# A change to a kernel

A Trainium2 kernel in raw Bass. Each change is traced through the code before it is run; then its result is given, and at the end why.

## The inputs

From the reference program:

~~~python
D_MODEL = 1024
BATCH = 1
SEQ = 1024
DEPTH = 2
N_MEM = 256
EPS = 1e-6
MLA_HEADS = 8
MLA_NOPE = 64
MLA_ROPE = 32
MLA_V = 64
MLA_Q_RANK = 256
MLA_KV_RANK = 128
ROPE_THETA = 10000.0
Q_BLOCK = 128
SSM_HEADS = 4
SSM_HEADDIM = 64
SSM_INNER = SSM_HEADS * SSM_HEADDIM
SSM_GROUPS = 2
SSM_STATE = 64
SSM_CONV = 4
SSM_CHUNK = 128
SSM_XBC = SSM_INNER + 2 * SSM_GROUPS * SSM_STATE
LRU_WIDTH = 256
LRU_BLOCKS = 4
LRU_BLOCK = LRU_WIDTH // LRU_BLOCKS
LRU_CONV = 4
LRU_C = 8.0
MEM_HEADS = 4
MEM_HEAD_DIM = D_MODEL // MEM_HEADS
D_FF = 4 * D_MODEL
MLA_OUT = MLA_HEADS * MLA_V
MIX_WIDTH = MLA_OUT + SSM_INNER + LRU_WIDTH
IN_SPLITS = (
    MLA_Q_RANK,
    MLA_KV_RANK,
    MLA_ROPE,
    SSM_INNER,
    SSM_INNER,
    SSM_GROUPS * SSM_STATE,
    SSM_GROUPS * SSM_STATE,
    SSM_HEADS,
    LRU_WIDTH,
    LRU_WIDTH,
)
D_IN_PROJ = sum(IN_SPLITS)
kernel_name = "hymba_mla_ssd_rglru_trunk"
~~~

The reference program's inputs, by name, type and shape:

~~~text
x: float32 [1, 1024, 1024]
mem: float32 [1, 256, 1024]
positions: int32 [1, 1024]
mix_norm_g: float32 [2, 1024]
w_in: float32 [2, 1024, 1700]
mla_q_norm_g: float32 [2, 256]
mla_kv_norm_g: float32 [2, 128]
mla_w_uq: float32 [2, 256, 768]
mla_w_ukv: float32 [2, 128, 1024]
mla_out_g: float32 [2, 512]
ssm_conv_w: float32 [2, 4, 512]
ssm_conv_b: float32 [2, 512]
ssm_dt_bias: float32 [2, 4]
ssm_a_log: float32 [2, 4]
ssm_d: float32 [2, 4]
ssm_norm_g: float32 [2, 256]
lru_conv_w: float32 [2, 4, 256]
lru_conv_b: float32 [2, 256]
lru_w_a: float32 [2, 4, 64, 64]
lru_b_a: float32 [2, 4, 64]
lru_w_i: float32 [2, 4, 64, 64]
lru_b_i: float32 [2, 4, 64]
lru_lambda: float32 [2, 256]
lru_out_g: float32 [2, 256]
w_out: float32 [2, 1024, 1024]
xattn_norm_g: float32 [2, 1024]
mem_norm_g: float32 [2, 1024]
w_mq: float32 [2, 1024, 1024]
w_mk: float32 [2, 1024, 1024]
w_mv: float32 [2, 1024, 1024]
w_mo: float32 [2, 1024, 1024]
mlp_norm_g: float32 [2, 1024]
w_mlp1: float32 [2, 1024, 4096]
w_mlp2: float32 [2, 4096, 1024]
final_norm_g: float32 [1024]
~~~

## The kernel

This version passes the check below. Parts that the changes do not touch are left out, as marked.

~~~python
from contextlib import ExitStack
import numpy as np
import concourse.bass as bass
from concourse import mybir
F32 = mybir.dt.float32
F32R = mybir.dt.float32r
I32 = mybir.dt.int32
ALU = mybir.AluOpType
ACT = mybir.ActivationFunctionType
AX = mybir.AxisListType
P = 128
DEPTH = 2
T = 1024
HT = 512
NBLK = T // P
D = 1024
DC = D // P
NMEM = 256
EPS = 1e-6
HEADS, NOPE, ROPE, DV = 8, 64, 32, 64
DQ = NOPE + ROPE
QR, KVR = 256, 128
SH, SP_, SN, SG = 4, 64, 64, 2
SI = SH * SP_
LW = 256
# ... lines 26 to 55 left out
TWO_PI = (6.28125, 0.0019350051879882812, 3.019916e-07)
class Chain:
    def __init__(self, eng, sem):
        self.eng, self.sem, self.n = eng, sem, 0
# ... lines 60 to 66 left out
def trunk(nc, xT, memT, posb, ropec, small, final_g, wt, wv, wh, lruw, outT):
    ctx = ExitStack()
    base = 16512
    K = 1024
    def at(name, offset, shape, dt=F32):
        return nc.alloc_sbuf_tensor_at(name, shape, dt, offset=base + offset, align_bytes=4)
    def sem(name):
        return ctx.enter_context(nc.semaphore(name))
    with ctx:
        A, B, RAW = 32 * K, 96 * K, 160 * K
# ... lines 77 to 79 left out
        CST = G2 + 8256
        x = at("x", 0, [P, DC, T])
        hA = at("hA", A, [P, 2, DC, T], F32R)
        hB = at("hB", B, [P, 2, DC, T], F32R)
        hm = at("hm", A, [P, 2, FFB // P, T], F32R)
        qT = [at("qT0", A, [P, T]), at("qT1", B + 24 * K, [P, T])]
        kT = [at("kT0", A + 4 * K, [P, T]), at("kT1", B + 28 * K, [P, T])]
        q_tmp = at("q_tmp", A + 8 * K, [P, T])
        chunk = at("chunk", A + 12 * K, [P, 4, P])
        v_tok = at("v_tok", A + 16 * K, [P, NBLK, HEADS * DV])
        y_mla = at("y_mla", A + 32 * K, [P, NBLK, HEADS * DV])
        prob = at("prob", A + 48 * K, [P, 2, T])
# ... lines 92 to 96 left out
        gt_s = at("gt_s", B + 32 * K, [P, 2, T])
# ... lines 98 to 111 left out
        sq = at("sq", G1 + 8 * K, [P, T])
# ... lines 113 to 122 left out
        cos_s = at("cos_s", G2, [P, T])
        sin_s = at("sin_s", G2 + 4 * K, [P, T])
        mem_s = at("mem_s", G2, [P, DC, NMEM])
        xprob = at("xprob", G2, [P, 2, XH, NMEM])
        ident = at("ident", CST, [P, P])
# ... lines 128 to 130 left out
        state = at("state", CST + 2048, [P, 2, SP_])
        sm = at("sm", CST + 2560, [P, NSM])
        o = CST + 2560 + 4 * NSM
        dtt = at("dtt", o, [P, NBLK, SH])
        att = at("att", o + 128, [P, NBLK, SH])
# ... lines 136 to 139 left out
        mx = at("mx", o + 340, [P, 2, 4])
        nmx = at("nmx", o + 372, [P, 2, 4])
        rsum = at("rsum", o + 404, [P, 2, 4])
        rinv = at("rinv", o + 436, [P, 2, 4])
        aneg = at("aneg", o + 468, [P, SH])
        spt = at("spt", o + 484, [P, 2, 2])
        epsc = at("epsc", o + 500, [P, 1])
# ... lines 147 to 178 stand in the diff
                pool.memset(epsc[:, :], EPS)
                for m in (tri_le, tri_gt, future):
                    pool.memset(m[:, :], 1.0)
                pool.memset(ident[:, :], 0.0).then_inc(cst, 1)
                pool.wait_ge(cst, 1)
                pool.affine_select(out=ident[:, :], in_=ident[:, :], compare_op=ALU.not_equal, fill=1.0,
# ... lines 185 to 187 left out
                pool.affine_select(out=tri_gt[:, :], in_=tri_gt[:, :], compare_op=ALU.is_gt, fill=0.0,
                                   base=0, pattern=[[-1, P]], channel_multiplier=1)
                pool.affine_select(out=future[:, :], in_=future[:, :], compare_op=ALU.is_gt, fill=0.0,
                                   base=0, pattern=[[1, P]], channel_multiplier=-1).then_inc(cst, 1)
# ... lines 192 to 233 stand in the diff
                pe.wait_ge(p_sum, 1)
                for b in range(2):
                    last = pe.matmul(ps[:, 0, b:b + 1], msq[:, 0, b * P:(b + 1) * P], ones[:, 0:1], start=True, stop=True)
                last.then_inc(p_mm, 1)
                pe.wait_ge(p_sum, 2)
                for b in range(2):
                    last = pe.matmul(ps[:, 1, b * P:(b + 1) * P], rcol[:, b:b + 1].to_broadcast([P, P]), ident[:, :],
                                     start=True, stop=True)
                last.then_inc(p_mm, 1)
        first = sem("layer_first")
        ld_small, ld_wv, ld_wh, ld_lru, ld_rope, ld_mem = (
            sem(n) for n in ("ld_small", "ld_wv", "ld_wh", "ld_lru", "ld_rope", "ld_mem"))
        raw_ready = [sem(f"raw_ready{i}") for i in range(2)]
        raw_free = [sem(f"raw_free{i}") for i in range(2)]
        w_ready = [sem(f"w_ready{i}") for i in range(2)]
        t_ready = [sem(f"t_ready{i}") for i in range(2)]
        t_free = [sem(f"t_free{i}") for i in range(2)]
        chv, cha = sem("chain_v"), sem("chain_a")
        h_hi, h_lo = sem("h_hi"), sem("h_lo")
        sum_ready, col_ready, root_ready, rcol_ready, bc_ready, bc_done = (
            sem(n) for n in ("sum_ready", "col_ready", "root_ready", "rcol_ready", "bc_ready", "bc_done"))
        sq_ready, sq_used = sem("sq_ready"), sem("sq_used")
        sp_a, sp_v = sem("softplus_a"), sem("softplus_v")
        act_done = sem("act_done")
        conv_done = sem("conv_done")
        gate_ps, gate_done, lru_a, lru_v, lru_xr = (sem(n) for n in ("gate_ps", "gate_done", "lru_a", "lru_v", "lru_xr"))
        dt_ps, prep = sem("dt_ps"), sem("prep")
        v_ps, v_done = sem("v_ps"), sem("v_done")
        q_ps, k_ps, q_act, q_dve, k_act = (sem(n) for n in ("q_ps", "k_ps", "q_act", "q_dve", "k_act"))
        s_ps, s_max, s_exp, pt_ps, pt_sb, o_ps, o_done = (
            sem(n) for n in ("s_ps", "s_max", "s_exp", "pt_ps", "pt_sb", "o_ps", "o_done"))
# ... lines 265 to 271 stand in the diff
            sem(n) for n in ("xs_ps", "xs_max", "xs_exp", "xp_n", "xpt_ps", "xpt_sb", "xo_ps", "xo_hi", "xo_lo"))
        hm_t, hm_sq, hm_hi, hm_lo, hm_used = (sem(n) for n in ("hm_t", "hm_sq", "hm_hi", "hm_lo", "hm_used"))
        last_sem = sem("layer_last")
        SCALE = 1.0 / float(np.sqrt(DQ))
        XSCALE = 1.0 / float(np.sqrt(XD))
        N_MIX, N_CQ, N_CKV, N_LRU, N_SSM0, N_SSM1, N_XA, N_MLP = range(8)
        def g(name, i=0, n=1):
            return sm[:, SM[name] + i:SM[name] + i + n]
        def stat(t, i):
            return t[:, (i // 4) % 2, i % 4:i % 4 + 1]
        with nc.Fori(0, DEPTH) as layer:
            with nc.Block() as block:
                @block.sync
                def _(sp):
                    sp.dma_start(sm[:, :], small[layer, :, :]).then_inc(ld_small, 16)
                    def load_pair(i, tile):
                        for s in range(2):
                            sp.wait_ge(raw_free[s], i + 1)
                            sp.dma_start(raw[:, s, :], wt[layer, tile + s, :, :]).then_inc(raw_ready[s], 16)
                    load_pair(0, 0)
                    sp.dma_start(lw_s[:, :, :, :], lruw[layer, :, :, :, :]).then_inc(ld_lru, 16)
                    sp.dma_start(wv_s[:, :], wv[layer, :, :]).then_inc(ld_wv, 16)
                    with sp.Fori(1, R_OUT) as i:
# ... lines 295 to 302 stand in the diff
                        sp.wait_ge(k_ps, h * 2)
                        sp.dma_start(wh_s[:, :], wh[layer, h, :, :]).then_inc(ld_wh, 16)
                    sp.wait_ge(k_ps, 2 * HEADS)
                    sp.dma_start(wh_s[:, :], wh[layer, HEADS - 1, :, :]).then_inc(ld_wh, 16)
                    sp.wait_ge(q_dve, 3 * (HEADS + 1))
                    sp.dma_start(mem_s[:, :, :], memn_d).then_inc(ld_mem, 16)
# ... lines 309 to 311 left out
                def _(pool):
                    for s in range(2):
                        pool.sem_inc(raw_free[s], 1)
                    def split(r, s, used, n):
# ... lines 316 to 323 left out
                        pool.sem_inc(raw_free[s], 1)
# ... lines 325 to 358 left out
                def _(pe):
# ... lines 360 to 374 left out
                    def pair(r, u, rhs, cols=T, hooks=None):
                        for s in range(2):
                            pe.wait_ge(w_ready[s], r * 2 + 2)
                            pe.wait_ge(t_free[s], u + 1)
                            tile3(s, s, rhs, cols=cols, hooks=hooks if s == 0 else None).then_inc(t_ready[s], 1)
                    def of(h):
                        return lambda part, k, c, n: h[:, part, k, c:c + n]
                    def stats(i, src):
                        pe.wait_ge(sum_ready, i + 1)
                        if i:
                            pe.wait_ge(bc_done, i)
                        for b in range(NBLK):
                            last = pe.matmul(ps[:, 7, b:b + 1], src[:, b * P:(b + 1) * P], ones[:, 0:1], start=True, stop=True)
                        last.then_inc(col_ready, 1)
                        pe.wait_ge(rcol_ready, i + 1)
                        for b in range(NBLK):
                            last = pe.matmul(ps[:, 4 + b // 4, (b % 4) * P:(b % 4 + 1) * P],
                                             rcol[:, b:b + 1].to_broadcast([P, P]), ident[:, :], start=True, stop=True)
                        last.then_inc(bc_ready, 1)
                    def lru_gates(ch):
                        pe.wait_ge(lru_xr, ch + 1)
                        if ch == 0:
                            pe.wait_ge(bc_done, N_CKV + 1)
# ... lines 398 to 409 left out
                    stats(N_MIX, ss)
                    with pe.Fori(1, 3) as i:
                        pair(i, i, of(hA))
                    stats(N_CQ, sq)
                    stats(N_CKV, lr[:, 1, :])
                    pair(3, 3, of(hA))
# ... lines 416 to 429 stand in the diff
                    for b in range(NBLK):
                        if b >= 4:
                            pe.wait_ge(v_done, b - 3)
# ... lines 433 to 439 stand in the diff
                        for k in range(2):
                            last = pe.matmul(ps[:, 7, :], wq[:, k, :], cq_s[:, k, half * HT:(half + 1) * HT],
                                             start=(k == 0), stop=(k == 1))
                        last.then_inc(q_ps, 1)
                    def q_read(head, n):
                        pe.wait_ge(q_act, head * 2 + n)
                        pe.wait_ge(q_dve, head * 3 + n)
# ... lines 447 to 449 left out
                    def side(i, h):
# ... lines 451 to 473 left out
                        elif i == 6:
                            pe.wait_ge(m_exp, h * 2 + 2)
                            pe.wait_ge(m_ck, h + 1)
                            pe.matmul(ps[:, 7, 0:P], chunk[0:SN, 2, :], chunk[0:SN, 3, :],
                                      start=True, stop=True).then_inc(m_row, 1)
# ... lines 479 to 488 stand in the diff
                                rows = slice(gr * SN, (gr + 1) * SN)
                                for hh in range(2):
                                    dst = ps[hh * SP_:(hh + 1) * SP_, 7, gr * P:(gr + 1) * P]
                                    pe.matmul(dst, xd[:, 2 * gr + hh, :], sw[:, gr, hh, :], start=True, stop=False)
                                    pe.matmul(dst, state[rows, hh, :], ce[rows, hh, :], start=False, stop=True)
                                    last = pe.matmul(ps[rows, 7, 2 * P + hh * SP_:2 * P + (hh + 1) * SP_], bd[:, gr, hh, :],
                                                     xd[:, 2 * gr + hh, :], start=True, stop=True)
                                if gr == 0:
# ... lines 497 to 502 stand in the diff
                            w = min(4, i + 1 - j) * P
                            last = pe.matmul(ps[:, 2 * (m % 2) + j // 4, 0:w], qT[par][0:DQ, i * P:(i + 1) * P],
                                             kT[par][0:DQ, j * P:j * P + w], start=True, stop=True)
# ... lines 506 to 513 left out
                    def output(m, n, h):
                        pe.wait_ge(pt_sb, n + 1)
                        pe.wait_ge(o_done, n)
# ... lines 517 to 530 left out
                    pe.wait_ge(q_dve, 3)
                    scores(0)
                    with pe.Fori(0, HEADS // 2) as hp:
                        for m in range(2 * NBLK):
                            i, h, n = m % NBLK, hp * 2 + m // NBLK, hp * 16 + m
                            if i == NBLK - 1:
# ... lines 537 to 548 stand in the diff
                    pe.wait_ge(m_fin, HEADS)
                    stats(N_SSM0, sq)
                    stats(N_SSM1, ss)
                    pe.wait_ge(mix_v, NBLK)
# ... lines 553 to 634 left out
                    with pe.Fori(0, NFB) as b:
# ... lines 636 to 647 left out
                        pe.sem_inc(hm_used, 1)
                @block.scalar
                def _(act):
                    link = Chain(act, cha)
                    def softplus_a(i, v, e, l):
                        act.wait_ge(sp_v, 2 * i + 1)
                        link(act.activation(e, v, ACT.Abs))
                        link(act.activation(e, e, ACT.Exp, scale=-1.0))
                        act.activation(l, e, ACT.Ln, bias=ones[:, 0:1]).then_inc(sp_a, 1)
                    def root_of(i, width):
                        act.wait_ge(col_ready, i + 1)
                        act.activation(root[:, :], ps[:, 7, 0:8], ACT.Sqrt, bias=epsc[:, 0:1], scale=1.0 / width)\
                            .then_inc(root_ready, 1)
                    def keep_rstd(i):
# ... lines 662 to 667 stand in the diff
                        if k >= 1:
                            act.wait_ge(sq_used, k)
                        act.activation(sq[:, :], x[:, k, :], ACT.Square).then_inc(sq_ready, 1)
                    link(act.activation(aneg[:, :], g("a_log", 0, SH), ACT.Exp))
                    softplus_a(0, spt[:, 0, :], spt[:, 1, :], c8[:, 0, :])
                    root_of(N_MIX, D)
# ... lines 674 to 679 stand in the diff
                    def lru_act(ch):
                        for gate in range(2):
                            act.wait_ge(gate_ps, 2 * ch + gate + 1)
                            if gate == 0 and ch:
                                act.wait_ge(lru_v, 2 * ch)
                            act.activation(lr[:, gate, :], banks(4 + 2 * gate), ACT.Sigmoid,
                                           bias=g(("b_a", "b_i")[gate], ch)).then_inc(gate_done, 1)
                        act.wait_ge(gate_done, 2 * ch + 2)
                        link(act.activation(lr[:, 2, :], lr[:, 0, :], ACT.Exp, scale=c8[:, 1, ch:ch + 1]))
                        act.activation(lr[:, 0, :], lr[:, 0, :], ACT.Tanh, scale=c8[:, 0, ch:ch + 1]).then_inc(lru_a, 1)
                        act.wait_ge(lru_v, 2 * ch + 1)
                        act.activation(lr[:, 3, :], lr[:, 3, :], ACT.Sqrt, scale=2.0).then_inc(lru_a, 1)
                    lru_act(0)
                    for ch in range(2):
                        act.wait_ge(t_free[ch], 4 + 2)
# ... lines 695 to 704 stand in the diff
                    def keep_q(par, head, half):
                        act.wait_ge(q_ps, head * 2 + half + 1)
                        act.activation(qT[par][0:NOPE, half * HT:(half + 1) * HT], ps[0:NOPE, 7, :],
                                       ACT.Copy).then_inc(q_act, 1)
                    def keep_k(par, head, half):
# ... lines 710 to 712 left out
                    def probs(m, n):
# ... lines 714 to 717 left out
                        act.activation(prob[:, m % 2, 0:w], banks(2 * (m % 2))[:, 0:w], ACT.Exp,
                                       bias=stat(nmx, m), scale=SCALE, accum_out=stat(rsum, m)).then_inc(s_exp, 1)
# ... lines 720 to 724 left out
                    with act.Fori(0, HEADS // 2) as hp:
                        for m in range(2 * NBLK):
                            i, par = m % NBLK, m // NBLK
# ... lines 728 to 737 left out
                            if i == 3:
                                act.wait_ge(m_tr, h)
                                act.activation(chunk[:, :, :], xbc[:, :, bass.ds(h * P, P)], ACT.Copy).then_inc(m_ck, 1)
                            act.wait_ge(pt_ps, n + 1)
                            if m:
                                act.wait_ge(o_ps, n - 1)
                            act.activation(probT[:, m % 2, 0:(i + 1) * P], banks(4)[:, 0:(i + 1) * P],
# ... lines 745 to 751 stand in the diff
                        src = (z_s[:, 0, :], z_s[:, 1, :], gt_s[:, 0, :], gt_s[:, 1, :])[j]
                        if j == 0:
                            act.wait_ge(bc_done, N_SSM1 + 1)
# ... lines 755 to 762 left out
                    def residual_act(i, u, hdst, gain, done):
                        for s in range(2):
# ... lines 765 to 770 left out
                            act.activation(sq[:, :], x[:, m, :],
                                           ACT.Square).then_inc(sq_ready, 1)
# ... lines 773 to 778 left out
                    for half in range(2):
# ... lines 780 to 785 left out
                        act.activation(xv[:, :, half * HT:(half + 1) * HT], ps[:, 6:8, :], ACT.Copy).then_inc(mv_done, 1)
                    def xexp(i):
                        act.wait_ge(xs_max, i + 1)
                        for hd in range(XH):
                            ins = act.activation(xprob[:, i % 2, hd, :],
                                                 ps[:, 2 * (i % 2) + hd // 2, (hd % 2) * NMEM:(hd % 2 + 1) * NMEM],
                                                 ACT.Exp, bias=nmx[:, i % 2, hd:hd + 1], scale=XSCALE,
                                                 accum_out=rsum[:, i % 2, hd:hd + 1])
                        ins.then_inc(xs_exp, 1)
# ... lines 795 to 823 left out
                def _(dve):
# ... lines 825 to 828 left out
                    def softplus_v(i, out, v, e, l):
                        dve.wait_ge(sp_a, i + 1)
                        n = out.shape[-1]
                        u, w = (sq[:, 128:128 + n], sq[:, 192:192 + n])
                        link(dve.tensor_scalar(u, e, 1.0, None, ALU.add))
                        link(dve.tensor_scalar(w, u, -1.0, None, ALU.add))
                        link(dve.tensor_tensor(w, e, w, ALU.subtract))
                        link(dve.reciprocal(u, u))
                        link(dve.tensor_tensor(w, w, u, ALU.mult))
                        link(dve.tensor_tensor(w, w, l, ALU.add))
                        link(dve.scalar_tensor_tensor(out, v, 0.0, w, ALU.max, ALU.add))
                        return out
                    def rcol_of(i):
                        dve.wait_ge(root_ready, i + 1)
                        dve.reciprocal(rcol[:, :], root[:, :]).then_inc(rcol_ready, 1)
                    dve.wait_ge(ld_small, 16)
                    for k in range(DC):
                        dve.wait_ge(h_hi, k + 1)
                        dve.scalar_tensor_tensor(hA[:, 1, k, :], x[:, k, :], g("mix_g", k),
                                                 hA[:, 0, k, :].bitcast(F32), ALU.mult, ALU.subtract).then_inc(h_lo, 1)
                    link(dve.memset(ss[:, :], 0.0))
                    for k in range(DC):
                        dve.wait_ge(sq_ready, k + 1)
                        dve.tensor_tensor(ss[:, :], ss[:, :], sq[:, :], ALU.add).then_inc(sq_used, 1)
                        dve.wait_ge(sq_used, k + 1)
                    dve.sem_inc(sum_ready, 1)
                    link(dve.tensor_scalar(spt[:, 0, :], g("lam", 0, 2), -1.0, None, ALU.mult))
                    dve.sem_inc(sp_v, 1)
# ... lines 857 to 859 left out
                    dve.sem_inc(sp_v, 1)
# ... lines 861 to 863 left out
                    dve.wait_ge(bc_done, N_MIX + 1)
                    def take(t, out):
                        s, u = t % 2, t // 2
                        dve.wait_ge(t_ready[s], u + 1)
                        dve.tensor_tensor(out, banks(2 * s), rs[:, :], ALU.mult).then_inc(t_free[s], 1)
                        dve.wait_ge(t_free[s], u + 2)
                    def conv(t, out, w, b):
                        take(t, stage[:, 3:3 + T])
                        link(dve.tensor_scalar(out, stage[:, 3:3 + T], w[3], b, ALU.mult, ALU.add))
                        for k in (2, 1, 0):
                            ins = dve.scalar_tensor_tensor(out, stage[:, k:k + T], w[k], out, ALU.mult, ALU.add)
                            if k:
# ... lines 876 to 881 stand in the diff
                    link(dve.tensor_tensor(lr[:, 0, :], cq_s[:, 1, :], cq_s[:, 1, :], ALU.mult))
                    link(dve.tensor_tensor(sq[:, :], sq[:, :], lr[:, 0, :], ALU.add))
                    dve.sem_inc(sum_ready, 1)
                    take(T_CKV, ckv_s[:, :])
                    link(dve.tensor_tensor(lr[:, 1, :], ckv_s[:, :], ckv_s[:, :], ALU.mult))
                    dve.sem_inc(sum_ready, 1)
                    take(T_MISC, ss[:, :])
                    for ch in range(2):
                        conv(T_XR + ch, xr_s[:, ch, :], [g("lru_cw", 4 * ch + k) for k in range(4)], g("lru_cb", ch))
                        dve.sem_inc(lru_xr, 1)
                    rcol_of(N_CQ)
                    dve.wait_ge(bc_ready, N_CQ + 1)
                    for k in range(2):
                        last = dve.scalar_tensor_tensor(cq_s[:, k, :], cq_s[:, k, :], g("q_g", k), banks(4), ALU.mult, ALU.mult)
                    last.then_inc(bc_done, 1)
                    rcol_of(N_CKV)
                    dve.wait_ge(bc_ready, N_CKV + 1)
                    dve.scalar_tensor_tensor(ckv_s[:, :], ckv_s[:, :], g("kv_g"), banks(4), ALU.mult, ALU.mult)\
                        .then_inc(bc_done, 1)
                    for ch in range(2):
                        take(T_GT + ch, gt_s[:, ch, :])
                    def lru_dve(ch):
                        r_, i_, a_, d_ = (lr[:, j, :] for j in range(4))
                        dve.wait_ge(lru_a, 2 * ch + 1)
# ... lines 906 to 908 left out
                        dve.sem_inc(lru_v, 1)
                        link(dve.tensor_tensor(i_, i_, xr_s[:, ch, :], ALU.mult))
                        dve.wait_ge(lru_a, 2 * ch + 2)
                        link(dve.tensor_tensor(i_, i_, d_, ALU.mult))
                        link(dve.tensor_tensor_scan(d_, a_, i_, 0.0, ALU.mult, ALU.add))
                        dve.wait_ge(act_done, ch + 1)
                        link(dve.tensor_tensor(gt_s[:, ch, :], gt_s[:, ch, :], d_, ALU.mult))
                        dve.sem_inc(lru_v, 1)
                    lru_dve(0)
                    for ch in range(2):
                        take(T_Z + ch, z_s[:, ch, :])
                    lru_dve(1)
                    link(dve.tensor_tensor(sq[:, :], gt_s[:, 0, :], gt_s[:, 0, :], ALU.mult))
                    link(dve.tensor_tensor(lr[:, 3, :], gt_s[:, 1, :], gt_s[:, 1, :], ALU.mult))
                    link(dve.tensor_tensor(sq[:, :], sq[:, :], lr[:, 3, :], ALU.add))
                    dve.sem_inc(sum_ready, 1)
# ... lines 925 to 952 stand in the diff
                        cols = slice(half * HT, (half + 1) * HT)
                        dve.wait_ge(q_ps, head * 2 + half + 1)
# ... lines 955 to 963 stand in the diff
                        src = banks(2 * (m % 2))
                        link(dve.scalar_tensor_tensor(src[:, i * P:(i + 1) * P], future[:, :], NEG,
                                                      src[:, i * P:(i + 1) * P], ALU.mult, ALU.add))
                        link(dve.tensor_reduce(stat(mx, m), src[:, 0:(i + 1) * P], AX.X, ALU.max))
                        dve.tensor_scalar(stat(nmx, m), stat(mx, m), -SCALE, None, ALU.mult).then_inc(s_max, 1)
                    def head_out(m, n, h):
                        dve.wait_ge(o_ps, n + 1)
                        link(dve.reciprocal(stat(rinv, m), stat(rsum, m)))
                        dve.tensor_scalar(y_mla[:, m % NBLK, bass.ds(h * DV, DV)], ps[:, 6, 0:DV],
                                          stat(rinv, m), None, ALU.mult).then_inc(o_done, 1)
                    def ssm_step(i, h):
                        if i == 3:
# ... lines 976 to 978 left out
                            dve.sem_inc(m_aU, 1)
                        elif i == 5:
                            dve.wait_ge(m_exp, h * 2 + 2)
                            for gr in range(SG):
                                rows = slice(gr * SN, (gr + 1) * SN)
                                ins = dve.tensor_tensor(ce[rows, :, :],
# ... lines 985 to 987 left out
                        elif i == 6:
                            dve.wait_ge(m_cb, h + 1)
                            dve.tensor_tensor(cbm[:, :, :], ps[:, 7, 0:2 * P].rearrange("p (g t) -> p g t", g=SG),
                                              tri_le[:, :].unsqueeze(1).to_broadcast([P, SG, P]), ALU.mult).then_inc(m_op, 1)
                            dve.wait_ge(m_op, h * 3 + 1)
                            dve.tensor_tensor(sw[:, :, :, :], cbm[:, :, :].unsqueeze(2).to_broadcast([P, SG, 2, P]),
                                              EL[:, :, :].rearrange("p (g a) t -> p g a t", g=SG), ALU.mult).then_inc(m_op, 1)
                            dve.wait_ge(m_tr, h + 1)
# ... lines 996 to 998 left out
                            dve.tensor_tensor(bd[:, :, :, :],
# ... lines 1000 to 1002 left out
                                              .to_broadcast([P, SG, 2, SN]), ALU.mult).then_inc(m_op, 1)
                        elif i == 7:
# ... lines 1005 to 1012 left out
                            for gr in range(SG):
                                ins = dve.scalar_tensor_tensor(xs_s[:, gr, bass.ds(h * P, P)], xs_s[:, gr, bass.ds(h * P, P)],
                                                               g("d_skip", gr), ps[:, 7, gr * P:(gr + 1) * P],
                                                               ALU.mult, ALU.add)
                            link(ins)
                            dve.tensor_tensor(z_s[:, :, bass.ds(h * P, P)], z_s[:, :, bass.ds(h * P, P)],
# ... lines 1019 to 1024 stand in the diff
                        for m in range(2 * NBLK):
                            i, par = m % NBLK, m // NBLK
                            h, n = hp * 2 + par, hp * 16 + m
                            row_max(m + 1, n + 1)
                            if m:
# ... lines 1030 to 1035 stand in the diff
                    dve.wait_ge(m_fin, HEADS)
                    link.restart()
                    dve.tensor_tensor(sq[:, :], z_s[:, 0, :], z_s[:, 0, :], ALU.mult).then_inc(sum_ready, 1)
                    dve.tensor_tensor(ss[:, :], z_s[:, 1, :], z_s[:, 1, :], ALU.mult).then_inc(sum_ready, 1)
                    for i, n in ((0, N_SSM0), (1, N_SSM1)):
                        rcol_of(n)
# ... lines 1042 to 1051 stand in the diff
                        dve.tensor_scalar(y_mla[:, b, :], y_mla[:, b, :], rcol[:, b:b + 1], None, ALU.mult).then_inc(mix_v, 1)
                    for j in range(4):
                        src = (z_s[:, 0, :], z_s[:, 1, :], gt_s[:, 0, :], gt_s[:, 1, :])[j]
# ... lines 1055 to 1063 left out
                    def residual(i, u, hdst, gain, done):
                        for s in range(2):
# ... lines 1066 to 1068 left out
                            dve.tensor_tensor(xm, banks(2 * s), xm, ALU.add).then_inc(t_free[s], 1)
# ... lines 1070 to 1075 left out
                            dve.tensor_tensor(ss[:, :], ss[:, :], sq[:, :], ALU.add).then_inc(sq_used, 1)
                            dve.wait_ge(sq_used, m + done + 1)
                    link(dve.memset(ss[:, :], 0.0))
                    for i in range(DC // 2):
                        residual(i, U_OUT, hA, "xattn_g", DC)
                        if i == 0:
                            dve.wait_ge(ld_mem, 16)
                            for k in range(DC):
                                ins = dve.tensor_scalar(mem_s[:, k, :], mem_s[:, k, :], g("mem_g", k), None, ALU.mult)
                            link(ins)
                            dve.sem_inc(mg_v, 1)
                    dve.sem_inc(sum_ready, 1)
# ... lines 1088 to 1091 left out
                    dve.wait_ge(bc_done, N_XA + 1)
# ... lines 1093 to 1150 left out
        with nc.Block() as block:
# ... lines 1152 to 1160 left out
            def _(act):
                for k in range(DC):
                    if k >= 1:
                        act.wait_ge(f_v, k)
                    act.activation(sq[:, :], x[:, k, :], ACT.Square).then_inc(f_a, 1)
# ... lines 1166 to 1179 left out
            def _(dve):
                for k in range(DC):
                    dve.wait_ge(f_a, k + 1)
                    if k == 0:
                        dve.tensor_copy(ss[:, :], sq[:, :]).then_inc(f_v, 1)
                    else:
                        dve.tensor_tensor(ss[:, :], ss[:, :], sq[:, :], ALU.add).then_inc(f_v, 1)
# ... lines 1187 to 1191 left out
                dve.sem_inc(f_v, 1)
# ... lines 1193 to 1201 left out
def kernel(**inputs):
# ... lines 1203 to 1206 left out
    i = {k: _np.asarray(v) for k, v in inputs.items()}
    L = DEPTH
    xT = i["x"][0].T.reshape(DC, P, T).transpose(1, 0, 2)
# ... lines 1210 to 1219 stand in the diff
    w_in = _np.concatenate([w[:, :, C_CQ:C_CQ + QR], w[:, :, C_CKV:C_CKV + KVR], misc,
                            w[:, :, C_XR:C_XR + LW], w[:, :, C_GT:C_GT + LW], w[:, :, C_Z:C_Z + SI],
                            w[:, :, C_XS:C_XS + SI + 2 * SG * SN]], axis=2)
    w1 = _tiles(i["w_mlp1"]).reshape(L, NFB, 4, P, TILE)
    w2 = _tiles(i["w_mlp2"], rows=FFB, cols=2 * P).reshape(L, NFB, 4, P, TILE)
    mlp = _np.concatenate([w1, w2], axis=2).reshape(L, -1, P, TILE)
# ... lines 1226 to 1271 left out
~~~

## The check

Each version is built for the chip and then run in the instruction-level simulator with its race detector on. The run must end, and the outputs must be finite and agree with the reference within bounds. A version can fail by a data race, a semaphore race, a deadlock, NaN or inf, wrong values, a read of memory that it has not written, or a refusal by the build. The simulator fills memory that was never written with NaN and refuses most reads of bytes that still belong to an earlier tile. The race detector takes semaphore waits and drains, with what follows from them, as order. Queue order serves between TensorE's matmuls and transposes, except in the row-tile case below; on another engine it does not order a compute instruction's write after an earlier compute instruction's read, whatever the distance. It also counts as data races, when nothing orders them, two engines on one PSUM bank and 32-partition quadrant, reads included; two matmuls from different row tiles of one tiling mode into one bank and quadrant; and two Pool instructions in which different Q7 cores both read or both write the same 16 partitions, the cores being counted from each operand's start partition. A wait on an engine's compute instruction covers its earlier compute instructions. Most reads of SBUF or PSUM bytes last written under another tensor's name are refused, padding included.

## Change 1, to the kernel above

~~~diff
--- before.py
+++ after.py
@@ -147,32 +147,31 @@
         ps = ctx.enter_context(nc.psum_tensor("ps", [P, 8, HT], F32))
         def banks(b, n=2):
             return ps[:, b:b + n, :].rearrange("p b t -> p (b t)")
-        rope_d = nc.dram_tensor("rope_tables", [2, P, T], F32, kind="Internal").ap()
+        rope_d = nc.dram_tensor("rope_tables", [P, T], F32, kind="Internal").ap()
         memn_d = nc.dram_tensor("memory_normed", [P, DC, NMEM], F32, kind="Internal").ap()
-        ld0, cst, pv, pa, pm, pst, p_sum, p_mm = (
-            sem(n) for n in ("ld0", "constants", "pre_chain", "pre_act", "pre_dve", "pre_store", "pre_sum", "pre_mm"))
+        ld_m, ld_p, ld_x, cst, pv, pa, pm, pst, p_sum, p_mm = (
+            sem(n) for n in ("ld_memory", "ld_positions", "ld_x", "constants", "pre_chain", "pre_act", "pre_dve",
+                             "pre_store", "pre_sum", "pre_mm"))
         with nc.Block() as block:
             pos_i = at("pos_i", A, [P, T], I32)
             posf = at("posf", A + 4 * K, [P, T])
             ang = at("ang", A + 8 * K, [P, T])
             turn = at("turn", A + 12 * K, [P, T])
             red = at("red", A + 16 * K, [P, T])
-            tab = at("tab", A + 20 * K, [P, 2, T])
-            rc = at("rc", A + 28 * K, [P, 2])
+            rc = at("rc", A + 28 * K, [P, 3])
             msq = at("msq", A + 32 * K, [P, DC, NMEM])
-            memp = at("memp", A + 40 * K, [P, DC, NMEM])
+            memp = at("memp", B, [P, DC, NMEM])
+            tab = at("tab", B + 20 * K, [P, T])
             @block.sync
             def _(sp):
-                sp.dma_start(pos_i[:, :], posb).then_inc(ld0, 16)
-                sp.dma_start(rc[:, :], ropec).then_inc(ld0, 16)
-                sp.dma_start(memp[:, :, :], memT).then_inc(ld0, 16)
-                sp.dma_start(x[:, :, :], xT).then_inc(ld0, 16)
+                sp.dma_start(memp[:, :, :], memT).then_inc(ld_m, 16)
+                sp.dma_start(rc[:, :], ropec).then_inc(ld_p, 16)
+                sp.dma_start(pos_i[:, :], posb).then_inc(ld_p, 16)
+                sp.dma_start(x[:, :, :], xT).then_inc(ld_x, 16)
                 sp.wait_ge(pa, 2)
-                sp.dma_start(rope_d.rearrange("a p t -> p a t"), tab[:, :, :]).then_inc(pst, 16)
-                sp.wait_ge(pm, 3)
+                sp.dma_start(rope_d, tab[:, :]).then_inc(pst, 16)
+                sp.wait_ge(pm, 2)
                 sp.dma_start(memn_d, memp[:, :, :]).then_inc(pst, 16)
-                sp.wait_ge(pst, 32)
-                sp.wait_ge(ld0, 64)
             @block.gpsimd
             def _(pool):
                 pool.memset(ones[:, :], 1.0)
@@ -192,42 +191,36 @@
             @block.vector
             def _(dve):
                 link = Chain(dve, pv)
-                dve.wait_ge(ld0, 64)
+                dve.wait_ge(ld_m, 16)
+                link(dve.tensor_tensor(msq[:, :, :], memp[:, :, :], memp[:, :, :], ALU.mult))
+                for w in (4, 2, 1):
+                    link(dve.tensor_tensor(msq[:, 0:w, :], msq[:, 0:w, :], msq[:, w:2 * w, :], ALU.add))
+                dve.sem_inc(p_sum, 1)
+                dve.wait_ge(ld_p, 32)
                 link(dve.tensor_copy(posf[:, :], pos_i[:, :]))
                 link(dve.tensor_scalar(ang[:, :], posf[:, :], rc[:, 0:1], None, ALU.mult))
-                for half, quarter in ((0, 0.25), (1, 0.0)):
-                    link(dve.tensor_scalar(turn[:, :], ang[:, :], float(1 / (2 * np.pi)), quarter, ALU.mult, ALU.add))
-                    link(dve.tensor_scalar(turn[:, :], turn[:, :], 12582912.0, None, ALU.add))
-                    link(dve.tensor_scalar(turn[:, :], turn[:, :], -12582912.0, None, ALU.add))
-                    if half:
-                        dve.wait_ge(pa, 1)
-                    link(dve.scalar_tensor_tensor(red[:, :], turn[:, :], -TWO_PI[0], ang[:, :], ALU.mult, ALU.add))
-                    link(dve.scalar_tensor_tensor(red[:, :], turn[:, :], -TWO_PI[1], red[:, :], ALU.mult, ALU.add))
-                    link(dve.scalar_tensor_tensor(red[:, :], turn[:, :], -TWO_PI[2], red[:, :], ALU.mult, ALU.add))
-                    if not half:
-                        link(dve.tensor_scalar(red[:, :], red[:, :], float(np.pi / 2), None, ALU.add))
-                    link(dve.tensor_scalar(red[:, :], red[:, :], 3.1415925, -3.1415925, ALU.min, ALU.max))
-                    dve.sem_inc(pm, 1)
-                link(dve.tensor_tensor(msq[:, :, :], memp[:, :, :], memp[:, :, :], ALU.mult))
-                for c in range(1, DC):
-                    link(dve.tensor_tensor(msq[:, 0, :], msq[:, 0, :], msq[:, c, :], ALU.add))
-                dve.sem_inc(p_sum, 1)
-                dve.wait_ge(pa, 3)
+                dve.wait_ge(pa, 1)
                 link(dve.reciprocal(rcol[:, 0:2], root[:, 0:2]))
                 dve.sem_inc(p_sum, 1)
+                link(dve.tensor_scalar(turn[:, :], ang[:, :], float(1 / (2 * np.pi)), rc[:, 1:2], ALU.mult, ALU.add))
+                link(dve.tensor_scalar(turn[:, :], turn[:, :], 12582912.0, None, ALU.add))
+                link(dve.tensor_scalar(turn[:, :], turn[:, :], -12582912.0, None, ALU.add))
+                link(dve.scalar_tensor_tensor(red[:, :], turn[:, :], -TWO_PI[0], ang[:, :], ALU.mult, ALU.add))
+                link(dve.scalar_tensor_tensor(red[:, :], turn[:, :], -TWO_PI[1], red[:, :], ALU.mult, ALU.add))
+                link(dve.scalar_tensor_tensor(red[:, :], turn[:, :], -TWO_PI[2], red[:, :], ALU.mult, ALU.add))
+                link(dve.tensor_scalar(red[:, :], red[:, :], rc[:, 2:3], None, ALU.add))
+                link(dve.tensor_scalar(red[:, :], red[:, :], 3.1415925, -3.1415925, ALU.min, ALU.max))
+                dve.sem_inc(pm, 1)
                 dve.wait_ge(p_mm, 2)
-                for c in range(DC):
-                    last = dve.tensor_tensor(memp[:, c, :], memp[:, c, :], ps[:, 1, 0:NMEM], ALU.mult)
-                last.then_inc(pm, 1)
+                dve.tensor_tensor(memp[:, :, :], memp[:, :, :],
+                                  ps[:, 1, 0:NMEM].unsqueeze(1).to_broadcast([P, DC, NMEM]), ALU.mult).then_inc(pm, 1)
             @block.scalar
             def _(act):
-                for half in range(2):
-                    act.wait_ge(pm, half + 1)
-                    act.activation(tab[:, half, :], red[:, :], ACT.Sin).then_inc(pa, 1)
-                    act.wait_ge(pa, half + 1)
                 act.wait_ge(cst, 2)
                 act.wait_ge(p_mm, 1)
                 act.activation(root[:, 0:2], ps[:, 0, 0:2], ACT.Sqrt, bias=epsc[:, 0:1], scale=1.0 / D).then_inc(pa, 1)
+                act.wait_ge(pm, 1)
+                act.activation(tab[:, :], red[:, :], ACT.Sin).then_inc(pa, 1)
             @block.tensor
             def _(pe):
                 pe.wait_ge(cst, 2)
@@ -265,7 +258,6 @@
         m_ck, m_aU, m_dec, m_exp, m_row, m_cb, m_tr, m_op, m_y, m_fin = (
             sem(n) for n in ("m_ck", "m_aU", "m_dec", "m_exp", "m_row", "m_cb", "m_tr", "m_op", "m_y", "m_fin"))
         mix_a, mix_v, mix_ps, mix_hi, mix_lo = (sem(n) for n in ("mix_a", "mix_v", "mix_ps", "mix_hi", "mix_lo"))
-        mix_sum = sem("mix_sum")
         mg_v, mg_hi, mg_lo = sem("mg_v"), sem("mg_hi"), sem("mg_lo")
         mv_ps, mv_done = sem("mv_ps"), sem("mv_done")
         xs_ps, xs_max, xs_exp, xp_n, xpt_ps, xpt_sb, xo_ps, xo_hi, xo_lo = (
@@ -295,8 +287,9 @@
                         load_pair(i, 2 * i)
                     sp.wait_ge(conv_done, 6)
                     sp.wait_ge(gate_done, 4)
-                    sp.dma_start(cos_s[:, :], rope_d[0, :, :]).then_inc(ld_rope, 16)
-                    sp.dma_start(sin_s[:, :], rope_d[1, :, :]).then_inc(ld_rope, 16)
+                    sp.wait_ge(pst, 32)
+                    sp.dma_start(cos_s[NOPE:P, :], rope_d[0:NOPE, :]).then_inc(ld_rope, 16)
+                    sp.dma_start(sin_s[NOPE:P, :], rope_d[NOPE:P, :]).then_inc(ld_rope, 16)
                     load_pair(R_OUT, 2 * R_OUT)
                     sp.dma_start(wh_s[:, :], wh[layer, 0, :, :]).then_inc(ld_wh, 16)
                     with sp.Fori(1, HEADS) as h:
@@ -416,14 +409,14 @@
                     lru_gates(0)
                     pair(4, 4, of(hA))
                     lru_gates(1)
-                    with pe.Fori(5, 7) as i:
-                        pair(i, i, of(hA))
+                    pair(5, 5, of(hA))
                     pe.wait_ge(gate_done, 4)
-                    stats(N_LRU, sq)
-                    pe.wait_ge(prep, 1)
                     for b in range(NBLK):
                         last = pe.transpose(ps[:, 6, b * 32:(b + 1) * 32], ss[0:32, b * P:(b + 1) * P], ident[0:32, 0:32])
                     last.then_inc(dt_ps, 1)
+                    stats(N_LRU, sq)
+                    pair(6, 6, of(hA))
+                    pe.wait_ge(prep, 1)
                     pe.wait_ge(ld_wv, 16)
                     pe.wait_ge(t_free[0], U_OUT + 1)
                     pe.wait_ge(t_free[1], U_OUT + 1)
@@ -433,7 +426,7 @@
                         pe.matmul(ps[:, b % 4, :], ckv_s[:, b * P:(b + 1) * P], wv_s[:, :],
                                   start=True, stop=True).then_inc(v_ps, 1)
                     pe.wait_ge(v_done, NBLK)
-                    pe.wait_ge(prep, 3)
+                    pe.wait_ge(prep, 2)
                     wq = wh_s[:, 0:2 * P].rearrange("p (k c) -> p k c", k=2)
                     wk = wh_s[:, 2 * P:WH]
                     def project_q(half):
@@ -479,10 +472,6 @@
                             pe.wait_ge(m_row, h * 2 + 1)
                             pe.matmul(ps[:, 7, P:2 * P], chunk[SN:2 * SN, 2, :], chunk[SN:2 * SN, 3, :],
                                       start=True, stop=True).then_inc(m_cb, 1)
-                            pe.wait_ge(m_op, h * 3 + 1)
-                            for c in range(3):
-                                last = pe.transpose(ps[:, 7, c * P:(c + 1) * P], chunk[:, c, :], ident[:, :])
-                            last.then_inc(m_tr, 1)
                         else:
                             pe.wait_ge(m_op, h * 3 + 3)
                             for gr in range(SG):
@@ -497,6 +486,11 @@
                                     last.then_inc(m_row, 1)
                                     pe.wait_ge(m_row, h * 2 + 2)
                             last.then_inc(m_y, 1)
+                    def ssm_by_token(h):
+                        pe.wait_ge(m_op, h * 3 + 1)
+                        for c in range(3):
+                            last = pe.transpose(ps[:, 7, c * P:(c + 1) * P], chunk[:, c, :], ident[:, :])
+                        last.then_inc(m_tr, 1)
                     def scores(m):
                         i, par = m % NBLK, (m // NBLK) % 2
                         for j in range(0, i + 1, 4):
@@ -537,12 +531,15 @@
                                 pe.wait_ge(q_dve, h * 3 + 6)
                             pe.wait_ge(s_exp, n)
                             scores(m + 1)
+                            if i == NBLK - 1:
+                                side(i, h)
                             if m:
                                 output(m - 1, n - 1, hp * 2 + (m - 1) // NBLK)
-                            if m < 2 * NBLK - 1:
+                            if i < NBLK - 1:
                                 side(i, h)
                             probs_T(m, n)
-                        side(NBLK - 1, h)
+                            if i == NBLK - 2:
+                                ssm_by_token(h)
                         output(m, n, h)
                     pe.wait_ge(o_done, HEADS * NBLK)
                     pe.wait_ge(s_exp, HEADS * NBLK + 1)
@@ -662,6 +659,7 @@
                         act.wait_ge(bc_ready, i + 1)
                         act.activation(rs[:, :], banks(4), ACT.Copy).then_inc(bc_done, 1)
                     act.wait_ge(ld_small, 16)
+                    act.wait_ge(ld_x, 16)
                     for k in range(DC):
                         act.activation(hA[:, 0, k, :], x[:, k, :], ACT.Copy, scale=g("mix_g", k)).then_inc(h_hi, 1)
                     for k in range(DC):
@@ -674,6 +672,7 @@
                     keep_rstd(N_MIX)
                     root_of(N_CQ, QR)
                     root_of(N_CKV, KVR)
+                    act.wait_ge(pst, 32)
                     for ch in range(2):
                         act.wait_ge(t_free[ch], 3 + 2)
                         act.activation(gt_s[:, ch, :], gt_s[:, ch, :], ACT.Gelu_apprx_tanh).then_inc(act_done, 1)
@@ -695,10 +694,11 @@
                         act.activation(z_s[:, ch, :], z_s[:, ch, :], ACT.Silu).then_inc(act_done, 1)
                     lru_act(1)
                     for j, dst in enumerate((xs_s[:, 0, :], xs_s[:, 1, :], b_s[:, :], c_s[:, :])):
+                        if j == 1:
+                            root_of(N_LRU, LW)
+                            softplus_a(1, sq[:, 0:32], sq[:, 32:64], sq[:, 64:96])
                         act.wait_ge(conv_done, 3 + j)
                         act.activation(dst, dst, ACT.Silu).then_inc(act_done, 1)
-                    root_of(N_LRU, LW)
-                    softplus_a(1, sq[:, 0:32], sq[:, 32:64], sq[:, 64:96])
                     for b in range(NBLK):
                         act.wait_ge(v_ps, b + 1)
                         act.activation(v_tok[:, b, :], ps[:, b % 4, :], ACT.Copy).then_inc(v_done, 1)
@@ -745,7 +745,10 @@
                                            ACT.Copy).then_inc(pt_sb, 1)
                     root_of(N_SSM0, SI // SG)
                     root_of(N_SSM1, SI // SG)
-                    act.wait_ge(mix_sum, 1)
+                    act.wait_ge(o_done, HEADS * NBLK)
+                    for b in range(NBLK):
+                        ins = act.activation(prob[:, 0, 0:HT], y_mla[:, b, :], ACT.Square, accum_out=stat(mx, b))
+                        link(ins)
                     act.activation(root[:, :], mx[:, :, :].rearrange("p a b -> p (a b)"), ACT.Sqrt,
                                    bias=epsc[:, 0:1], scale=1.0 / (HEADS * DV)).then_inc(mix_a, 1)
                     for j in range(4):
@@ -876,6 +879,7 @@
                                 link(ins)
                         link(ins)
                         dve.sem_inc(conv_done, 1)
+                    dve.wait_ge(pst, 32)
                     take(T_CQ, cq_s[:, 0, :])
                     take(T_CQ + 1, cq_s[:, 1, :])
                     link(dve.tensor_tensor(sq[:, :], cq_s[:, 0, :], cq_s[:, 0, :], ALU.mult))
@@ -925,28 +929,29 @@
                     for j, (t, dst) in enumerate(((T_XS, xs_s[:, 0, :]), (T_XS + 1, xs_s[:, 1, :]),
                                                   (T_B, b_s[:, :]), (T_C, c_s[:, :]))):
                         conv(t, dst, [g("ssm_cw", 4 * j + k) for k in range(4)], g("ssm_cb", j))
-                    rcol_of(N_LRU)
-                    dve.wait_ge(bc_ready, N_LRU + 1)
-                    for ch in range(2):
-                        last = dve.scalar_tensor_tensor(gt_s[:, ch, :], gt_s[:, ch, :], g("lru_g", ch), banks(4), ALU.mult, ALU.mult)
-                    last.then_inc(bc_done, 1)
-                    dve.sem_inc(prep, 1)
+                        if j == 0:
+                            rcol_of(N_LRU)
+                            dve.wait_ge(bc_ready, N_LRU + 1)
+                            for ch in range(2):
+                                last = dve.scalar_tensor_tensor(gt_s[:, ch, :], gt_s[:, ch, :], g("lru_g", ch), banks(4), ALU.mult, ALU.mult)
+                            last.then_inc(bc_done, 1)
+                            dve.sem_inc(prep, 1)
+                            dve.wait_ge(dt_ps, 1)
+                            v, e, l = (sq[:, 32 * j:32 * j + 32] for j in range(3))
+                            v3 = v.rearrange("p (b h) -> p b h", h=SH)
+                            link(dve.tensor_tensor(v3, ps[:, 6, 0:256].rearrange("p (b c) -> p b c", c=32)[:, :, 0:SH],
+                                                   g("dt_b", 0, SH).unsqueeze(1).to_broadcast([P, NBLK, SH]), ALU.add))
+                            dve.sem_inc(sp_v, 1)
+                        elif j == 1:
+                            softplus_v(1, dtt[:, :, :].rearrange("p b h -> p (b h)"), v, e, l)
+                            link(dve.tensor_tensor(att[:, :, :], dtt[:, :, :],
+                                                   aneg[:, :].unsqueeze(1).to_broadcast([P, NBLK, SH]), ALU.mult))
+                            link(dve.memset(state[:, :, :], 0.0))
                     dve.wait_ge(ld_rope, 32)
                     dve.tensor_tensor(kT[0][NOPE:DQ, :], ss[NOPE:DQ, :], cos_s[NOPE:DQ, :], ALU.mult)
                     link(dve.tensor_tensor(q_tmp[NOPE:DQ, :], ss[DQ:P, :], sin_s[DQ:P, :], ALU.mult))
                     for par in range(2):
                         link(dve.tensor_tensor(kT[1 - par][NOPE:DQ, :], kT[0][NOPE:DQ, :], q_tmp[NOPE:DQ, :], ALU.add))
-                    dve.sem_inc(prep, 1)
-                    dve.wait_ge(dt_ps, 1)
-                    v, e, l = (sq[:, 32 * j:32 * j + 32] for j in range(3))
-                    v3 = v.rearrange("p (b h) -> p b h", h=SH)
-                    link(dve.tensor_tensor(v3, ps[:, 6, 0:256].rearrange("p (b c) -> p b c", c=32)[:, :, 0:SH],
-                                           g("dt_b", 0, SH).unsqueeze(1).to_broadcast([P, NBLK, SH]), ALU.add))
-                    dve.sem_inc(sp_v, 1)
-                    softplus_v(1, dtt[:, :, :].rearrange("p b h -> p (b h)"), v, e, l)
-                    link(dve.tensor_tensor(att[:, :, :], dtt[:, :, :],
-                                           aneg[:, :].unsqueeze(1).to_broadcast([P, NBLK, SH]), ALU.mult))
-                    link(dve.memset(state[:, :, :], 0.0))
                     dve.sem_inc(prep, 1)
                     dve.wait_ge(act_done, 8)
                     def rotate_q(par, head, half):
@@ -955,9 +960,9 @@
                         dve.tensor_tensor(qT[par][NOPE:DQ, cols], ps[NOPE:DQ, 7, :], cos_s[NOPE:DQ, cols], ALU.mult)
                         link(dve.tensor_tensor(q_tmp[NOPE:DQ, cols], ps[DQ:P, 7, :], sin_s[DQ:P, cols], ALU.mult))
                         dve.sem_inc(q_dve, 1)
-                        if half:
-                            dve.tensor_tensor(qT[par][NOPE:DQ, :], qT[par][NOPE:DQ, :], q_tmp[NOPE:DQ, :],
-                                              ALU.add).then_inc(q_dve, 1)
+                    def rotate_add(par):
+                        dve.tensor_tensor(qT[par][NOPE:DQ, :], qT[par][NOPE:DQ, :], q_tmp[NOPE:DQ, :],
+                                          ALU.add).then_inc(q_dve, 1)
                     def row_max(m, n):
                         dve.wait_ge(s_ps, n + 1)
                         i = m % NBLK
@@ -1019,6 +1024,7 @@
                                               xs_s[:, :, bass.ds(h * P, P)], ALU.mult).then_inc(m_fin, 1)
                     for half in range(2):
                         rotate_q(0, 0, half)
+                    rotate_add(0)
                     row_max(0, 0)
                     with dve.Fori(0, HEADS // 2) as hp:
                         link.restart()
@@ -1030,6 +1036,8 @@
                                 head_out(m - 1, n - 1, hp * 2 + (m - 1) // NBLK)
                             if i < 2:
                                 rotate_q(1 - par, h + 1, i)
+                            elif i == 4:
+                                rotate_add(1 - par)
                             ssm_step(i, h)
                         head_out(m, n, h)
                     dve.wait_ge(o_done, HEADS * NBLK)
@@ -1042,10 +1050,6 @@
                         dve.wait_ge(bc_ready, n + 1)
                         dve.scalar_tensor_tensor(z_s[:, i, :], z_s[:, i, :], g("ssm_g", i), banks(4), ALU.mult, ALU.mult)\
                             .then_inc(bc_done, 1)
-                    for b in range(NBLK):
-                        link(dve.tensor_tensor(q_tmp[:, 0:HT], y_mla[:, b, :], y_mla[:, b, :], ALU.mult))
-                        link(dve.tensor_reduce(mx[:, b // 4, b % 4:b % 4 + 1], q_tmp[:, 0:HT], AX.X, ALU.add))
-                    dve.sem_inc(mix_sum, 1)
                     dve.wait_ge(mix_a, 1)
                     link(dve.reciprocal(rcol[:, :], root[:, :]))
                     for b in range(NBLK):
@@ -1210,10 +1214,10 @@
     memT = i["mem"][0].T.reshape(DC, P, NMEM).transpose(1, 0, 2)
     posb = _np.broadcast_to(i["positions"].reshape(1, T), (P, T))
     inv = (10000.0 ** (-_np.arange(ROPE // 2) * 2.0 / ROPE)).astype(_np.float32)
-    ropec = _np.zeros((P, 2), _np.float32)
-    for r in (NOPE, DQ):
-        for half in range(2):
-            ropec[r + 16 * half:r + 16 * half + 16, 0] = inv if half else -inv
+    ropec = _np.zeros((P, 3), _np.float32)
+    ropec[:, 0] = _np.tile(_np.concatenate([-inv, inv]), P // ROPE)
+    ropec[0:NOPE, 1] = 0.25
+    ropec[0:NOPE, 2] = _np.float32(_np.pi / 2)
     w = i["w_in"]
     swapped = _np.concatenate([w[:, :, C_KR + 16:C_KR + 32], w[:, :, C_KR:C_KR + 16]], axis=2)
     misc = _np.concatenate([w[:, :, C_DT:C_DT + 64], w[:, :, C_KR:C_KR + 32], swapped], axis=2)
~~~

### Trace

1. The hunks, in order.
 - Preamble setup: `rope_d` becomes [P, T]; `ld0` splits into `ld_m`, `ld_p`, `ld_x`; `rc` is [P, 3]; `memp` moves to B and `tab` to B+20K; SP's closing waits go.
 - Preamble DVE/ACT: tree sum over `msq`, one sine pass over 128 rows, `pm` and `pa` recounted.
 - `mix_sum` is removed.
 - SP: waits `pst` 32, then loads partitions 64..127 of `cos_s`/`sin_s`.
 - PE: dt transposes (bank 6) go before `stats(N_LRU, sq)`, pair 6 after it; `prep` counts to 2.
 - PE head loop: `ssm_by_token` is split off, `side(7)` goes before `output`.
 - ACT: waits on `ld_x` and `pst`; LRU root and softplus move into the SiLU loop; the mixer squares move to ACT (`prob`, `mx`, `root`).
 - DVE: wait on `pst`; LRU and dt work moves into the conv loop; `rotate_add` at i == 4; the mixer sum is removed.
 - Host: `ropec` has three columns.

2. Preamble counts. DVE waits `ld_m` 16 for `memp` and `ld_p` 32 for both position loads, each a full total. The tree does 0:4 += 4:8, 0:2 += 2:4, 0:1 += 1:2, linked, so block 0 holds all eight. PE sees `p_sum` 1 and gives `p_mm` 1; ACT's root gives `pa` 1; DVE's reciprocal gives `p_sum` 2. DVE's `pm` 1 lets ACT make `tab` (`pa` 2), and SP stores it. The last multiply gives `pm` 2. There is no cycle. Its one PSUM tensor input is bank 1, broadcast with step 0, which is legal for VectorE.

3. Table values. Rows 0..63 have quarter 0.25 and offset pi/2, so they hold cosines; rows 64..127 hold sines. The frequency pattern is [-inv, inv] per 32 rows, the same as the old rows 64 and 96. `rope_d[0:NOPE]` lands on `cos_s[64:128]` and `rope_d[NOPE:P]` on `sin_s[64:128]`. Reads use `cos_s[NOPE:DQ]` and `sin_s[DQ:P]`, both loaded. The signs and coverage hold.

4. Can a layer write hit a store still in flight? The stores read B..B+8K and B+20K..B+24K. ACT's `hA` writes are at A..A+64K, below B = 96K. DVE waits `pst` 32 before `take(T_CQ, ...)`, and ACT before `gt_s`. `qT[1]` starts at B+24K, just past `tab`. The addresses of `lw_s`, `wv_s` and the split weights are in left-out lines, so nothing is concluded there. `x` is gated by `ld_x` on ACT, and DVE reads it after `h_hi`. Both semaphores are created before `first` and are only waited on at their final values.

5. LRU and dt section. Tiles 10 and 11 are pair 5 if the host concatenation sets the order. DVE finishes conv j=0 (`conv_done` 3), and then `rcol_of(N_LRU)` needs ACT's root. ACT passes `conv_done` 3, then does `root_of`, which needs `col_ready` 4. PE gives that from `sum_ready` 4, issued before the convs. DVE raises `bc_done` 4 and then `sp_v` 3, which `softplus_a(1)` waits for; `sp_a` 2 releases DVE at j=1, after `conv_done` 4. Pair 6 needs only takes from conv 0 and 1. This closes without a cycle.

6. Is bank 6 safe for the early transposes? PE waits `gate_done` 4, so the sigmoid reads of banks 6 and 7 are over. `ss` was filled by `take(T_MISC, ...)` before `lru_xr`, which `lru_gates` waits on. Stats use banks 7 and 4 to 5, pair 6 uses banks 0 to 3. DVE's read of bank 6 comes before `prep` 2, and PE waits for that before the attention part. DVE writes `sq[:, 0:32]` only after `bc_ready` for N_LRU, past PE's reads of `sq`.

7. Head loop. At i=6 PE issues `side(6)`, `probs_T`, then waits `m_op` 3h+1; DVE makes `cbm` once `m_cb` h+1 arrives, then waits `m_tr` h+1, so they alternate. At i=7 `side` waits `m_op` 3h+3, produced in DVE's i=6 step, before DVE's `head_out(6)` needs `o_ps`. For `q_dve`, head h+1 reaches 3h+6 at i=4, before PE's wait at i=7. The `q_read` waits between the next head's projections are for 3(h+1)+1 and 3(h+1)+2, also met. The total is 27, SP's threshold. `rotate_add` reads half results already linked; the `row_max` links that follow cover its read of `q_tmp`.

8. Mixer squares on ACT. `act.wait_ge(o_done, HEADS * NBLK)` orders the `y_mla` writes and DVE's last `mx` accesses, because head_out for the last block follows `row_max(m + 1)` on DVE. `prob[:, 0, 0:HT]`: the extra exp with `s_exp` 129 is waited for by PE before `stats(N_SSM0, sq)`, and `root_of(N_SSM0, ...)` waits on that stats' `col_ready`. The squares are linked, and `stat(mx, b)` gives eight distinct columns. This data is ordered.

9. What else went with `mix_sum`? Its increment stood on DVE after both passes of the `rcol_of(n)` loop and behind the linked squares and sums, whose waits cover the reciprocals, so it also told ACT that `root` had been read. `root_of(N_SSM1, ...)` writes `root` and raises `root_ready`; DVE then does `dve.reciprocal(rcol[:, :], root[:, :])`. ACT next writes `root` again in `act.activation(root[:, :], mx...)`. What orders that write after DVE's read?

10. Testing each wait between the two ACT writes. `o_done` 128 was reached inside the head loop; DVE itself waits for it before `m_fin` and the SSM statistics, so it says nothing of a later reciprocal. Each `link(ins)` waits on ACT's own chain. There is no wait on `rcol_ready`, `bc_ready` or `bc_done`: `act.wait_ge(bc_done, N_SSM1 + 1)` stands after the `root` write, in the j loop. For the earlier pair the order does exist: `root_of(N_SSM1)` waits `col_ready`, which PE raises after `bc_done` for N_SSM0, past that reciprocal. The third write has no such path. All ACT lines from `root_of(N_SSM1, ...)` to the write are printed, so no hidden line closes it.

11. Does timing help? Eight squares of 512 columns take several microseconds, so the reciprocal would normally finish first and the values would be right. Between ScalarE and VectorE the detector counts only waits and drains, with what follows from them, and the Trainium skill's overview states that engines run independently and synchronise only through semaphores. ScalarE's write and VectorE's read of the same `root` bytes are unordered.

12. Weighing. The preamble, LRU reorder and head loop close on the printed lines, with hidden addresses as residual doubt. The write after read on `root` between ACT and DVE is there on every schedule, in the first layer already. The forecast is a data race on `root`, reported before any wrong value could matter.

Verdict before the run: it fails with a data race (chance of passing: 7 in 100).

### Result

The version failed with a data race.

~~~text
RaceCondition: Single-core race (core 0)
WRITE(root_106) without proper synchronization with prior op READ(root_106) which is DVE instruction #612, but this WRITE is only synchronized with DVE instructions through #611.
Prior Instruction I-4921 : DVE Reciprocal wait:S[root_ready]>=6 out=[dt.float32@rcol_107_set:[[8, 128], [1, 8]]] in=[dt.float32@root_106_set:[[8, 128], [1, 8]]]  update:S[rcol_ready]++1
Current Instruction I-3904 : ACT Activation wait:S[chain_a]>=15 out=[dt.float32@root_106_set:[[8, 128], [1, 8]]] in=[dt.float32@mx_108_set:[[8, 128], [1, 8]], dt.float32@epsc_114_set:[[1, 128], [1, 1]], 0.001953125, 0] func=ActivationFunctionType.Sqrt  update:S[mix_a]++1
~~~

## Trying a fix

Steps 9 and 10 found this fault. I-3904 is ACT's mixer Sqrt writing `root`, waiting only for `chain_a` 15; I-4921 is DVE's reciprocal at `root_ready` 6, instruction #612, while ACT is ordered through #611. ACT needs `rcol_ready` 6, raised by that very read.

~~~diff
--- before.py
+++ after.py
@@ -750,4 +750,5 @@
                         ins = act.activation(prob[:, 0, 0:HT], y_mla[:, b, :], ACT.Square, accum_out=stat(mx, b))
                         link(ins)
+                    act.wait_ge(rcol_ready, N_SSM1 + 1)
                     act.activation(root[:, :], mx[:, :, :].rearrange("p a b -> p (a b)"), ACT.Sqrt,
                                    bias=epsc[:, 0:1], scale=1.0 / (HEADS * DV)).then_inc(mix_a, 1)
~~~

The wait for `rcol_ready` 6 puts DVE's read of `root` before ACT's write. DVE reaches that reciprocal without anything ACT issues after `root_of(N_SSM1, ...)`, so no cycle forms. The next increment of `rcol_ready` comes after `mix_a`, hence after the wait. The mixer's own reciprocal raises no `rcol_ready`, so the count stays 6. What remains is a second fault behind the first, in left-out addresses or the reordered sections; a pass is likely. Chance of passing: 84 in 100.

The patched version passed the check.

The run confirms that the wait on `rcol_ready` removes the race and uncovers no second fault in this check; the patched version was not run on a chip. It cures the fault. Only the mixer's Sqrt waits, so the eight squares may still overlap DVE's SSM statistics, and nothing of the change is given up. That the next `rcol_ready` increment follows `mix_a` rests partly on left-out lines.

## Why change 1 failed

The deciding rule is the race detector's: waits and drains make order. The Trainium skill's overview likewise says engines synchronise only through semaphores, so the hazard is real on a chip. Before the change ACT waited for `mix_sum`, which DVE raised after both `rcol_of(n)` passes. Whether a run on a chip is ever harmed was not tested.

The trace in hindsight. The forecast was right. Steps 9 and 10 decided it: they asked what else left with `mix_sum` and tested each wait between the two ACT writes of `root`. Two numbers in the trace are false: step 10 gives `o_done` as 128, where 8 heads of 8 blocks make 64, and step 8 gives the `s_exp` wait as 129, where `HEADS * NBLK + 1` is 65. Neither changes the ordering argument. The patched version keeps the preamble, LRU reorder and head loop unchanged and passes, which settles for this check the doubts of steps 2 to 8. Step 4 left hidden addresses open, and step 7's claim about the next head's projections leans partly on the left-out callers of `q_read`. Step 11's timing, "would normally finish first", is a guess that no run tests.

To carry over. When work moves to another engine and its handoff semaphore is removed, list every earlier read and write that the old increment also covered. Then check that each later access that conflicts with one of them, here ACT's write of `root` after DVE's read, is still ordered after it, by a wait of its own or through a chain of other waits.
